# A change to a kernel

A Trainium2 kernel in raw Bass. Each change is traced through the code before it is run; then its result is given, and at the end why.

## The inputs

From the reference program:

~~~python
D_MODEL = 1024
BATCH = 1
SEQ = 512
DEPTH = 1
CHUNK = 64
QBLK = 128
N_MIXERS = 4
N_MEM = 256
ATT_HEADS = 16
ATT_HD = D_MODEL // ATT_HEADS
ML_HEADS = 4
ML_DK = D_MODEL // 2 // ML_HEADS
ML_DV = D_MODEL // ML_HEADS
GLA_HEADS = 4
GLA_DK = D_MODEL // 2 // GLA_HEADS
GLA_DV = D_MODEL // GLA_HEADS
GLA_RANK = 16
GLA_TAU = 16.0
XA_HEADS = 4
XA_HD = D_MODEL // XA_HEADS
D_FF = 2816
CONV_W = 3
DN_ALPHA = (2.0 * DEPTH) ** 0.25
DN_BETA = (8.0 * DEPTH) ** -0.25
LN_EPS = 1e-5
RMS_EPS = 1e-6
FOX_F_BIAS = 2.0
ML_F_BIAS = 3.0
SB_IN = 3 * D_MODEL
FOX_IN = 3 * D_MODEL + ATT_HEADS
ML_WIDTHS = [ML_HEADS * ML_DK, ML_HEADS * ML_DK, ML_HEADS * ML_DV, ML_HEADS * ML_DV, ML_HEADS, ML_HEADS]
GLA_WIDTHS = [GLA_HEADS * GLA_DK, GLA_HEADS * GLA_DK, GLA_HEADS * GLA_DV, GLA_HEADS * GLA_DV, GLA_RANK]
F32 = jnp.float32
DEPTH_2 = 2
N_A = DEPTH_2 // 2
N_B = DEPTH_2 - N_A
EPS = 1e-6
D_FF_2 = ((8 * D_MODEL + 3 * 256 - 1) // (3 * 256)) * 256
SSM_EXPAND = 2
CONV_W_2 = 4
def setup_inputs(seed=0):
    out = dict(first_inputs(seed))
    for name, value in second_inputs(seed + 1).items():
        if name != "x":
            out[name + "_2"] = value
    return out
def setup_inputs(seed=0):
    import zlib
    import numpy as np
    out = dict(_drawn_inputs(seed))
    spreads = {}
    factors = {'ffn_conv_b': 3.667, 'cmp_pos_k_2': 7.18}
    for name, (base, spread) in spreads.items():
        noise = np.random.default_rng([zlib.crc32(name.encode()), seed]).standard_normal(out[name].shape)
        drawn = base * np.exp(spread * noise) if base else spread * noise
        out[name] = __import__('jax').numpy.asarray(drawn.astype(out[name].dtype))
    for name, factor in factors.items():
        out[name] = (out[name] * factor).astype(out[name].dtype)
    return out
~~~

## The kernel

This version passes the check below. Parts that the changes do not touch are left out, as marked.

~~~python
from contextlib import ExitStack, contextmanager
import numpy as np
import concourse.bass as bass
from concourse import mybir
F32 = mybir.dt.float32
F32R = mybir.dt.float32r
BF16 = mybir.dt.bfloat16
ALU = mybir.AluOpType
ACT = mybir.ActivationFunctionType
AX = mybir.AxisListType
P = 128
SEQ, D = 512, 1024
TB = SEQ // P
KC = D // P
# ... lines 15 to 22 left out
KV, QG = 4, 4
N_CMP, CMP = 31, 32
# ... lines 25 to 28 left out
class Turns:
    def __init__(self):
        self.seen, self.turn, self.step = {}, None, {}
    def __call__(self, sem, n=1):
        self.seen[sem.name] = self.seen.get(sem.name, 0) + n
        value = self.seen[sem.name]
# ... lines 35 to 41 left out
        before = dict(self.seen)
# ... lines 43 to 118 left out
FREE0 = 4
# ... lines 120 to 127 left out
def build(nc, a, out):
    ctx = ExitStack()
    def sem(name):
        return ctx.enter_context(nc.semaphore(name))
# ... lines 132 to 134 left out
    def place(name, shape, dt=F32, at=None):
        size = int(np.prod(shape[1:])) * (2 if dt == BF16 else 4)
        offset = top[0] if at is None else at
        if at is None:
            top[0] += -(-size // 32) * 32
        return nc.alloc_sbuf_tensor_at(name, shape, dt, offset=offset)
# ... lines 141 to 145 left out
    acth = place("acth", [P, KC, SEQ], F32R)
    actl = place("actl", [P, KC, SEQ], F32R)
    h = place("h", [P, TB, D])
    ident = place("ident", [P, P])
# ... lines 150 to 175 left out
    ARENA = top[0]
    arena_end = 229368
    assert ARENA + 2 * FC * SEQ * 4 <= arena_end, (ARENA, arena_end)
    hid_h = place("hid_h", [P, FC, SEQ], F32R, at=ARENA)
    hid_l = place("hid_l", [P, FC, SEQ], F32R, at=ARENA + FC * SEQ * 4)
    o = ARENA
# ... lines 182 to 195 left out
    x_in = place("x_in", [P, 4, P], at=ARENA + 49152)
    o = ARENA + 69632
# ... lines 198 to 203 left out
    branch_n = place("branch_n", [P, TB, D], at=ARENA + 16384)
    square_n = place("square_n", [P, TB, D], at=ARENA + 32768)
    h_squares = place("h_squares", [P, D], at=ARENA)
    modulated = place("modulated", [P, 2, SEQ], at=ARENA + 8192)
    norm_diag = place("norm_diag", [P, TB, P], at=ARENA + 12288)
    gate_diag = place("gate_diag", [P, KC, P], at=WIDE)
    bct = place("bct", [P, 8, SEQ], at=ARENA)
    tok = place("tok", [P, SSM_G, TB, 512], at=ARENA + 16384)
    yh = place("yh", [P, DI // P, SEQ], F32R, at=ARENA + 16384)
    zt = place("zt", [P, DI // P, SEQ], at=ARENA + 49152)
    yl = place("yl", [P, DI // P, SEQ], F32R, at=ARENA + 49152)
    o = ARENA + 81920
# ... lines 216 to 241 left out
    o = ARENA
# ... lines 243 to 245 left out
    meml = place("meml", [P, KC, MEM], F32R, at=ARENA + 49152)
# ... lines 247 to 250 left out
    pxt = [place("pxt0", [P, MB, SEQ], at=o), place("pxt1", [P, MB, SEQ], at=ARENA)]; o += 4096
    o = ARENA
# ... lines 253 to 256 left out
    q_st = place("q_st", [P, QG, SEQ], F32R, at=o)
    v_st = place("v_st", [P, 2, TB, 2, 2, HD], F32R, at=o + 8192); o += 16384
    kdup_h = place("kdup_h", [P, 2 * KV, SEQ], F32R, at=o); o += 16384
    kcp = place("kcp", [P, 2, 16, KV * N_CMP], at=o)
# ... lines 261 to 265 left out
    pc = place("pc", [P, TB, 4 * QG, CMP], at=o)
    vb_g = place("vb_g", [P, QG * HD], at=o + 4096); o += 8192
    pnt_l = place("pnt_l", [P, CAUSAL], F32R, at=o - 3072)
    select = place("select", [P, 5, P], at=o); o += 2560
    hid_v = place("hid_v", [P, 2, KV, QG, CMP], at=o)
    vbd = place("vbd", [P, KV, QG * HD], at=o); o += 4096
    gates = place("gates", [P, TB, 48], at=COLS)
    nst = place("nst", [P, 2, 4, TB], at=o); o += 128
    assert o <= arena_end, (o, arena_end)
    kcph = [place(f"kcph{w}", [P, 16, KV * N_CMP], F32R, at=ARENA + 16384 * w) for w in range(2)]
    kcpl = place("kcpl", [P, 2, 16, KV * N_CMP], F32R, at=ARENA + 49152)
    rotary = place("rotary", [P, 2, SEQ], at=WIDE)
    rotary_q = place("rotary_q", [P, 2, SEQ], at=ARENA)
    rot_q = place("rot_q", [P, 2, 2, SEQ], at=ARENA + 4096)
    w_gate_h = place("w_gate_h", [P, KC, 48], F32R, at=WIDE)
    w_gate_l = place("w_gate_l", [P, KC, 48], F32R, at=WIDE + 1536)
# ... lines 282 to 287 stand in the diff
    w2k = place("w2k", [P, 2, 2, HD], at=WIDE + 7168)
    cst2 = place("cst2", [P, 4, TB * 4 * QG], at=WIDE + 7168)
    kcmp = place("kcmp", [P, KV, CMP], at=SUFFIX)
    SCORE_BANK = (4, 2, 0, 2)
    T_STRIPS = {3: 0, 2: 512, 0: 896, 1: 1024}
    def query_head(n):
        return (n // 2) ^ 1
    ROUNDS = ([(0, t) for t in range(4)], [(1, 1), (1, 2), (1, 3), (3, 3)], [(2, 2), (2, 3)])
    ROUND_STRIPS = ((0,), (1, 3), (2,))
    S_STRIPS = {0: 0, 1: 512, 3: 896, 2: 1024}
    ps = ctx.enter_context(nc.psum_tensor("ps", [P, 8, 512], F32))
# ... lines 299 to 301 left out
    marks = sem("marks")
    bank_free = sem("bank_free")
# ... lines 304 to 310 left out
    turned_hi = sem("turned_hi")
# ... lines 312 to 314 left out
    act_step = sem("act_step")
# ... lines 316 to 381 left out
    pool_step = sem("pool_step")
    out_done = sem("out_done")
    nsa_in = sem("nsa_in")
    dup_ready = sem("dup_ready")
    dup_free = sem("dup_free")
    hid_padded = sem("hid_padded")
    blocks_hi = sem("blocks_hi")
    blocks_lo = sem("blocks_lo")
    rot_in = sem("rot_in")
    rot_sin = sem("rot_sin")
# ... lines 392 to 397 stand in the diff
    v_hi = sem("v_hi")
    rot_hi = sem("rot_hi")
    gate_w = sem("gate_w")
    rotary_in = sem("rotary_in")
    gate_hi = sem("gate_hi")
    gate_lo = sem("gate_lo")
    gates_kept = sem("gates_kept")
    gates_turned = sem("gates_turned")
    c_scores = sem("c_scores")
    c_args = sem("c_args")
# ... lines 408 to 488 left out
    def _(sp_q):
        turns = Turns()
# ... lines 491 to 502 left out
        def token_loads(halves, w, c0, kc=KC):
            units = -(-kc // 4)
            with turns.loop(sp_q, halves, {unit_ready: units}) as i:
# ... lines 506 to 515 left out
        def program():
# ... lines 517 to 549 left out
            sp_q.wait_ge(rot_free, 2 * KV + QG)
# ... lines 551 to 571 left out
    def _(pe):
        turns = Turns()
        def product3(o, lh, ll, rh, rl, start, stop):
            nc.tensor.matmul(o, ll, rh, start=start, stop=False, skip_group_check=True)
            nc.tensor.matmul(o, lh, rl, start=False, stop=False, skip_group_check=True)
            return nc.tensor.matmul(o, lh, rh, start=False, stop=stop, skip_group_check=True)
        def banks_out(free=bank_free):
            pe.wait_ge(free, turns.seen.get(free.name, 0) + FREE0)
        def turns_out():
            pe.wait_ge(turned_free, turns.seen.get("turned_free", 0) + 4)
        def feature_turn(ah, al, n=SEQ, free=bank_free, behind=None):
            for u in range(2):
                pe.wait_ge(unit_ready, SLOTS + turns(unit_ready))
                wh = whi[:, u, :].rearrange("p (k c) -> p k c", k=KC)
                wl = wlo[:, u, :].rearrange("p (k c) -> p k c", k=KC)
                for j in range(2):
                    pe.wait_ge(free, turns(free))
                    for k in range(KC):
                        c = slice(P * j, P * j + P)
                        last = product3(ps[:, 2 * u + j, 0:n], wh[:, k, c], wl[:, k, c], ah[:, k, 0:n],
                                        al[:, k, 0:n], k == 0, k == KC - 1)
                    last.then_inc(marks, 1)
                    if behind and (u, j) in behind:
                        behind[u, j]()
# ... lines 596 to 610 left out
        def first_turn(before, turn, bank_wait):
            base = turns.seen[before.name]
            for half in range(2):
# ... lines 614 to 616 left out
                for u in range(2):
                    if half == 0:
                        pe.wait_ge(unit_ready, SLOTS + turns(unit_ready))
                    wh = whi[:, u, :].rearrange("p (k c) -> p k c", k=KC)
                    wl = wlo[:, u, :].rearrange("p (k c) -> p k c", k=KC)
# ... lines 622 to 637 left out
        def first_pair(before, turn, free=bank_free):
# ... lines 639 to 645 left out
        def token_half(ah, al, kc, nt, free, before_unit=None):
            units = -(-kc // 4)
            for u in range(units):
# ... lines 649 to 651 left out
                wh = whi[:, u % 2, :].rearrange("p (k c) -> p k c", c=512)
                wl = wlo[:, u % 2, :].rearrange("p (k c) -> p k c", c=512)
                k0, nk = unit_chunks(kc, u)
                for t in range(nt):
                    if u == 0:
                        pe.wait_ge(free, turns(free) + FREE0 - nt)
# ... lines 658 to 666 left out
        def last_half(ah, al, kc, free, turn=None):
            units = -(-kc // 4)
            a, b = units - 2, units - 1
            def block(u, t, mark):
# ... lines 671 to 673 left out
                wh = whi[:, u % 2, :].rearrange("p (k c) -> p k c", c=512)
                wl = wlo[:, u % 2, :].rearrange("p (k c) -> p k c", c=512)
# ... lines 676 to 713 left out
        def token_pairs(halves, ah, al, kc=KC, nt=TB, free=bank_free):
# ... lines 715 to 733 left out
        def stick_breaking():
# ... lines 735 to 849 left out
            token_half(acth, actl, KC, TB, bank_free, before_unit=early_scores)
# ... lines 851 to 861 left out
        def head_scores(hd):
            if hd == 0:
                pe.wait_ge(turned_free, turns.seen["turned_free"] + 4)
            for t in range(TB):
                bank = SCORE_BANK[hd] + t // 2
                if t % 2 == 0:
                    if hd == 1:
                        pe.wait_ge(bank_free, turns.seen["bank_free"] + bank + 1)
# ... lines 870 to 877 left out
        def head_turn(hd):
# ... lines 879 to 881 left out
            for m in range(MB):
                for t in range(TB):
                    last = nc.tensor.transpose(ps[:, 4 + m, P * t:P * t + P], px[:, hd % 2, t, P * m:P * m + P],
                                               ident[:])
# ... lines 886 to 916 left out
        def gated_ffn(turn=None):
# ... lines 918 to 920 left out
            def gated_pairs(pairs):
                with turns.loop(pe, pairs, {unit_ready: 2, hid_value: 2}):
                    for u in range(2):
                        pe.wait_ge(unit_ready, SLOTS + turns(unit_ready))
                        wh = whi[:, u, :].rearrange("p (k c) -> p k c", k=KC)
                        wl = wlo[:, u, :].rearrange("p (k c) -> p k c", k=KC)
                        for j in range(2):
                            if u == 0:
                                pe.wait_ge(hid_value, turns(hid_value) - 2 + HID0)
                            for k in range(KC):
                                c = slice(P * j, P * j + P)
                                last = product3(ps[:, 2 * u + j, :], wh[:, k, c], wl[:, k, c], acth[:, k, :],
                                                actl[:, k, :], k == 0, k == KC - 1)
# ... lines 934 to 936 left out
            pe.wait_ge(hid_value, turns.seen["hid_value"] + HID0)
            token_product(hid_h, hid_l, FC, branch_out, turn, rows=True, before_unit=hidden_units(FC))
        def value_units():
            for u in range(2):
                pe.wait_ge(unit_ready, SLOTS + turns(unit_ready))
                wh = whi[:, u, :].rearrange("p (k c) -> p k c", k=KC)
                wl = wlo[:, u, :].rearrange("p (k c) -> p k c", k=KC)
                for t in range(TB):
                    if u == 0:
                        pe.wait_ge(bank_free, turns(bank_free))
                    c = slice(P * t, P * t + P)
                    for k in range(KC):
                        last = product3(ps[:, t, 256 * u:256 * u + 256], acth[:, k, c], actl[:, k, c], wh[:, k, :],
                                        wl[:, k, :], u == 0 and k == 0, k == KC - 1)
# ... lines 951 to 953 left out
        def rotate_chunk(c, mats):
            pe.wait_ge(rot_in, turns(rot_in, 2))
            for keep, move in mats:
                if rotated[0] >= 4:
                    pe.wait_ge(rot_free, rotated[0] - 3)
                o = ps[:, 4 + rotated[0] % 4, :]
                nc.tensor.matmul(o, keep, rot_t[:, c % 2, 0, :], start=True, stop=False)
                nc.tensor.matmul(o, move, rot_t[:, c % 2, 1, :], start=False, stop=True).then_inc(rot_ready, 1)
                rotated[0] += 1
        def rotate_query(c):
            pe.wait_ge(rot_in, turns(rot_in))
            pe.wait_ge(rot_sin, c + 1)
            if c < 4:
                pe.wait_ge(bank_free, turns.seen["bank_free"] + c + 1)
            else:
                pe.wait_ge(rot_free, 2 * KV + c - 3)
            o = ps[:, c % 4, :]
            nc.tensor.matmul(o, ident[:], rot_q[:, c % 2, 0, :], start=True, stop=False)
            nc.tensor.matmul(o, select[:, 4, :], rot_q[:, c % 2, 1, :], start=False, stop=True).then_inc(rot_ready, 1)
            rotated[0] += 1
        def duplicates(first):
            for n in range(first, first + KV):
                if n >= 4:
# ... lines 977 to 983 stand in the diff
                    turn_block(2 * w + u, None, norm_diag)
                    if (w, u) == (0, 0):
                        banks_out()
                    if u == 0:
                        pe.wait_ge(blocks_lo, w + 1)
# ... lines 989 to 1003 stand in the diff
            for c in range(2):
                nc.tensor.matmul(ps[:, 4, 0:P], w2k[:, c, :, :], hid_k[:, c, :, :], start=c == 0, stop=c == 1)
            for g in range(KV):
                for c in range(2):
                    last = nc.tensor.matmul(ps[:, 5, HD * g:HD * g + HD],
                                            hid_v[:, c, g, :, :], w2v[:, c, :],
                                            start=g == 0 and c == 0, stop=c == 1, skip_group_check=True)
            last.then_inc(cmp_ready, 1)
        def gate_products():
            pe.wait_ge(gate_lo, 1)
            for k in range(KC):
                last = product3(ps[0:48, 4, :], w_gate_h[:, k, :], w_gate_l[:, k, :], acth[:, k, :], actl[:, k, :],
                                k == 0, k == KC - 1)
            last.then_inc(gates_raw, 1)
        def gates_turn():
            pe.wait_ge(gates_kept, 1)
            for t in range(TB):
                last = nc.tensor.transpose(ps[:, 5, 48 * t:48 * t + 48], gates_t[0:48, P * t:P * t + P],
                                           ident[0:48, 0:48])
            last.then_inc(gates_turned, 1)
        def compressed_weights(part):
# ... lines 1025 to 1028 left out
            for c in range(4):
                if part:
                    pe.wait_ge(bank_free, turns.seen["bank_free"] + c + 1)
                for side in range(2):
                    half = slice(HD * side, HD * side + HD)
# ... lines 1034 to 1040 left out
        def turn_compressed(part):
            pe.wait_ge(c_probs, part + 1)
            for g in (2 * part, 2 * part + 1):
                for tb in range(TB):
                    last = nc.tensor.transpose(ps[:, 4 + g, P * tb:P * tb + P], pc[:, tb, QG * g:QG * g + QG, :],
                                               ident[:])
                last.then_inc(c_turned, 1)
        def nsa_attention():
# ... lines 1049 to 1059 left out
            def strip_outputs(n, strips):
# ... lines 1061 to 1063 left out
                for sb in strips:
# ... lines 1065 to 1067 left out
                    product3(ps[0:rows, 6 + pair, P * sb:SEQ], *v, pnt_h[:, off:off + m], pnt_l[:, off:off + m],
                             n % 4 == 0 and sb == 0, False)
            def round_taken(ahead):
                before = turns.seen.get("n_lo", 0) + ahead
# ... lines 1072 to 1075 left out
            def group(g, final):
                for n in range(2 * QG):
                    if n + 1 == QG:
                        pe.wait_ge(q_in[1], turns(q_in[1], 64))
                    if n + 1 < 2 * QG:
# ... lines 1081 to 1089 left out
                    if n == QG + 1:
                        pe.wait_ge(n_taken, turns(n_taken))
                    for r, blocks in enumerate(ROUNDS):
                        if n:
                            strip_outputs(n - 1, ROUND_STRIPS[r])
                        if n == QG and r == 2:
# ... lines 1096 to 1098 left out
                        for b, (sb, tb) in enumerate(blocks):
# ... lines 1100 to 1102 left out
                            last = nc.tensor.transpose(ps[:, 4 + (3 * n + r) % 2, P * b:P * b + P],
                                                       pn[:, n % 2, off:off + P], ident[:])
                        last.then_inc(n_turned, 1)
                for r in range(3):
                    strip_outputs(2 * QG - 1, ROUND_STRIPS[r])
# ... lines 1108 to 1115 left out
        def turn_chunks():
            for j in range(4):
                pe.wait_ge(convolved, turns(convolved))
                pe.wait_ge(tok_free, turns(tok_free))
                for t in range(TB):
                    last = nc.tensor.transpose(ps[:, 4 + j, P * t:P * t + P], conv4[:, j, P * t:P * t + P], ident[:])
                last.then_inc(tok_turned, 1)
        def gates_and_sums():
            pe.wait_ge(wdt_lo, 1)
            pe.wait_ge(tok_free, turns.seen["tok_free"] + 4)
            for k in range(KC):
                last = product3(ps[0:SSM_H, 4, :], wdt_h[:, k, :], wdt_l[:, k, :], acth[:, k, :], actl[:, k, :],
# ... lines 1128 to 1151 left out
            for t in range(TB):
                last = nc.tensor.transpose(ps[0:2 * SSM_H, 7, P * t:P * t + P],
                                           acs[:, t, :, :].rearrange("p n h -> p (n h)"), ident[:])
            last.then_inc(acs_turned, 1)
            feature_turn(acth, actl)
# ... lines 1157 to 1171 left out
        def head_rows(hd):
            n = ROW_USERS.index(("head", hd))
            row_slot_free(n)
            for kb in (0, 1, 3, 2):
                bank, c0, _, w = decay_strip(n % 2, kb)
                nc.tensor.matmul(ps[:, bank, c0:c0 + w], pick[:, hd:hd + 1].to_broadcast([P, P]), acs_t[:, P * kb:SEQ],
                                 start=kb != 3, stop=False, skip_group_check=True)
            for kb, twice in ((0, 1), (1, 2), (2, 1)):
                bank, c0, _, w = decay_strip(n % 2, kb)
                blocks = ps[:, bank, :].rearrange("p (b c) -> p b c", c=P)[:, 0:1 + 3 * (twice - 1):3, :]
                last = nc.tensor.matmul(blocks, causal_b[:], ident_b[:].unsqueeze(1).to_broadcast([P, twice, P]),
                                        start=False, stop=True, skip_group_check=True)
            last.then_inc(acs_rows, 1)
        def pair_output(pair):
# ... lines 1186 to 1191 left out
            for kb in range(TB):
                for part in range(2):
                    for side in range(2):
                        hd, half = 2 * pair + side, slice(HD * side, HD * side + HD)
# ... lines 1196 to 1239 left out
        def params_turned():
            pe.wait_ge(params, 16 * N_PARAMS)
            pe.wait_ge(turned_free, turns(turned_free))
            for t in range(4):
                last = nc.tensor.transpose(ps[:, 4, P * t:P * t + P], x_in[:, t, :], ident[:])
            last.then_inc(turned, 1)
        banks_out()
        feature_turn(acth, actl, behind={(0, 1): params_turned})
        feature_pairs(3, acth, actl)
        token_pairs(1, acth, actl)
# ... lines 1250 to 1256 left out
        token_product(acth, actl, KC, h_sum, summed)
        first_pair(h_sum, summed)
        banks_out()
        feature_turn(acth, actl, behind={(0, 1): lambda: head_scores(0)})
        cross_attention()
        banks_out()
        token_product(acth, actl, KC, h_sum, summed,
                      before_unit=lambda u: pe.wait_ge(heads_free, 4 * u + 4))
        first_pair(h_sum, summed, conv_done)
        feature_pairs(FC // 2 - 1, acth, actl, free=conv_done)
# ... lines 1267 to 1270 left out
        feature_pairs(3, acth, actl, free=conv_done, behind={(0, 0): turn_chunks}, extra=tok_steps, out=False)
        feature_pairs(1, acth, actl, free=conv_done, behind={(0, 0): turn_chunks}, extra=tok_steps, out=False)
        feature_pairs(1, acth, actl, free=conv_done, out=False)
        gates_and_sums()
        scan()
        ssm_out()
        gated_ffn(scaled)
        first_pair(branch_out, scaled)
        banks_out()
# ... lines 1280 to 1288 stand in the diff
        rotate_query(1)
        compressed_weights(1)
        rotate_query(2)
        rotate_query(3)
        turn_compressed(0)
        rotate_query(4)
        rotate_query(5)
        turn_compressed(1)
        rotate_query(6)
        rotate_query(7)
# ... lines 1299 to 1303 left out
        token_product(acth, actl, KC, branch_out, scaled, rows=True)
        gated_ffn()
    @block.scalar
    def _(act):
        turns = Turns()
        def split(slot):
            act.wait_ge(raw_full[slot], turns(raw_full[slot], 16))
            nc.scalar.activation(whi[:, slot, :], raw[:, slot, :], ACT.Copy).then_inc(hi_ready, 1)
        PAIR = {marks: 4, raw_full[0]: 16, raw_full[1]: 16}
        def feature_copies(pairs, dst, scale=1.0, n=SEQ):
            with turns.loop(act, pairs, PAIR) as i:
                for u in range(2):
                    for j in range(2):
                        act.wait_ge(marks, turns(marks))
                        nc.scalar.activation(dst[:, 4 * i + 2 * u + j, 0:n], ps[:, 2 * u + j, 0:n], ACT.Copy,
                                             scale=scale).then_inc(bank_free, 1)
                    split(u)
        def token_splits(halves, kc=KC, nt=TB):
            units = -(-kc // 4)
            with turns.loop(act, halves, {marks: units - 1 + nt, raw_full[0]: 8 * units, raw_full[1]: 8 * units}):
# ... lines 1324 to 1326 left out
        def turned_hi_block(dst, t):
            for j in range(2):
                act.wait_ge(turned, turns(turned))
                nc.scalar.activation(dst[:, 4 * j:4 * j + 4, P * t:P * t + P], in_chunks(ps[:, 4 + (2 * t + j) % 4, :]),
                                     ACT.Copy).then_inc(turned_hi, 1)
            turns(turned_free, 2)
        def turned_his(dst, blocks=TB, chunks=KC):
            for r in range(blocks * chunks // 4):
                t, j = divmod(r, chunks // 4)
                act.wait_ge(turned, turns(turned))
                nc.scalar.activation(dst[:, 4 * j:4 * j + 4, P * t:P * t + P],
                                     ps[:, 4 + r % 4, :].rearrange("p (c q) -> p c q", c=4), ACT.Copy) \
                    .then_inc(turned_hi, 1)
            turns(turned_free, blocks * chunks // 4)
        def modulated_block(hi, t, gain, shift, chunks=KC):
            for j in range(chunks // 4):
# ... lines 1343 to 1357 left out
                nc.scalar.activation(hi[:, 4 * j:4 * j + 4, P * t:P * t + P],
                                     temporary.rearrange("p (c q) -> p c q", c=4), ACT.Copy).then_inc(turned_hi, 1)
# ... lines 1360 to 1362 left out
        def norm_factors(t):
# ... lines 1364 to 1367 left out
            nc.scalar.activation(norm_diag[:, t, :], ident[:], ACT.Copy, scale=norm_rstd[:, t:t + 1]) \
# ... lines 1369 to 1401 left out
        def load_gb(n):
            act.dma_start(gb[:, 0, :], a["ln_g"][0:1, n, :].to_broadcast([P, D])).then_inc(gb_in, 16)
            act.dma_start(gb[:, 1, :], a["ln_b"][0:1, n, :].to_broadcast([P, D])).then_inc(gb_in, 16)
        def stick_breaking():
            PARTS = (slice(0, 1024), slice(1024, PAIR_COLS))
            EARLY_PARTS = (slice(0, 1024), slice(1024, 2048), slice(2048, PAIR_COLS))
# ... lines 1408 to 1451 left out
            for pair in range(KC + 1):
# ... lines 1453 to 1467 left out
                if pair:
                    act.wait_ge(o_ready, pair)
                    nc.scalar.activation(acth[:, pair - 1, :], ps[:, 7, :], ACT.Copy).then_inc(evac_hi, 1)
# ... lines 1471 to 1489 left out
        def query_pairs():
            feature_copies(1, qx, 1.0 / 16)
            for u in range(2):
                for j in range(2):
                    act.wait_ge(marks, turns(marks))
                    nc.scalar.activation(qx[:, 4 + 2 * u + j, :], ps[:, 2 * u + j, :], ACT.Copy, scale=1.0 / 16) \
                        .then_inc(bank_free, 1)
# ... lines 1497 to 1499 left out
        def cross_attention():
            def turned_probs(hd):
                for m in range(MB):
# ... lines 1503 to 1505 left out
                    nc.scalar.activation(pxt[hd % 2][:, m, :], ps[:, 4 + m, :], ACT.Copy).then_inc(probs_copied, 1)
            def high(hd):
                for c in range(2):
                    act.wait_ge(heads_out, 2 * hd + c + 1)
                    nc.scalar.activation(acth[:, 2 * hd + c, :], ps[:, 6 + c, :], ACT.Copy).then_inc(evac_hi, 1)
# ... lines 1511 to 1521 left out
        def conv_ffn():
            turns(h_ready, 2 * TB)
            with turns.loop(act, FC // 2, PAIR | {hid_ready: 2, conv_done: 4, hid_value: 2}) as i:
# ... lines 1525 to 1533 left out
                for j in range(2):
                    act.wait_ge(conv_done, FREE0 + turns(conv_done))
# ... lines 1536 to 1538 left out
                for j in range(2):
                    act.wait_ge(hid_value, HID0 + turns(hid_value))
                    nc.scalar.activation(hid_h[:, 2 * i + j, :], conv_t[:, j, :], ACT.Copy).then_inc(evac_hi, 1)
                act.wait_ge(hid_ready, turns(hid_ready, 2))
        def branch_blocks(kc, home, squares, last=False, following=None):
# ... lines 1544 to 1554 left out
            for t in range(TB):
                act.wait_ge(marks, turns(marks))
                nc.scalar.activation(part(t, 0), in_chunks(ps[:, t, :]), ACT.Copy).then_inc(branch_out, 1)
            split(1)
            for t in range(TB):
                act.wait_ge(branch_out, FREE0 + turns(branch_out))
# ... lines 1561 to 1586 left out
        def load_gain(name, layer):
            act.dma_start(gb[:, 1, :], a[name][layer:layer + 1, :].to_broadcast([P, D])).then_inc(gb_in, 16)
        def modulation(gain, shift):
            return (lambda c: gains[:, gain, c:c + 1]), (lambda c: modv[:, shift + c:shift + c + 1])
        def gated_ffn(layer, last=False, following=None):
            with turns.loop(act, FC // 2, PAIR | {hid_ready: 2, hid_value: 2}) as i:
                for j in range(2):
                    act.wait_ge(marks, turns(marks))
                    nc.scalar.activation(conv_t[:, j, :], ps[:, j, :], ACT.Silu).then_inc(gated, 1)
# ... lines 1596 to 1598 left out
                for j in range(2):
                    act.wait_ge(hid_value, HID0 + turns(hid_value))
                    nc.scalar.activation(hid_h[:, 2 * i + j, :], conv_t[:, j, :], ACT.Copy).then_inc(evac_hi, 1)
# ... lines 1602 to 1604 left out
        def conv_pairs(pairs, first, to_tokens):
            with turns.loop(act, pairs, PAIR | {conv_done: 4, tok_turned: 4 * to_tokens}) as i:
# ... lines 1607 to 1616 left out
                for b in range(4):
                    act.wait_ge(conv_done, FREE0 + turns(conv_done))
                    nc.scalar.activation(conv4[:, b, :], conv4[:, b, :], ACT.Silu).then_inc(convolved, 1)
                split(1)
                if to_tokens:
                    for b in range(4):
                        act.wait_ge(tok_turned, turns(tok_turned))
                        nc.scalar.activation(tok[:, bass.ds(i, 1), :, P * b:P * b + P].rearrange("p g t f -> p (g t) f"),
                                             ps[:, 4 + b, :].rearrange("p (t f) -> p t f", t=TB), ACT.Copy) \
                            .then_inc(tok_free, 1)
        def mamba():
# ... lines 1628 to 1630 left out
            for n, name in enumerate(("ssm_dt_bias_2", "ssm_a_log_2", "ssm_d_2")):
                act.dma_start(heads[:, n, :], a[name].to_broadcast([P, SSM_H])).then_inc(heads_in, 16)
            conv_pairs(4, 0, True)
            act.wait_ge(wdt_in, 16)
            nc.scalar.activation(wdt_h[:], wdt[:], ACT.Copy).then_inc(wdt_hi, 1)
# ... lines 1636 to 1642 left out
            nc.scalar.activation(dt_t[0:SSM_H, :], ps[0:SSM_H, 4, :], ACT.Copy).then_inc(dt_kept, 1)
            for i in range(4):
                for u in range(2):
                    for j in range(2):
                        act.wait_ge(marks, turns(marks))
                        nc.scalar.activation(zt[:, 4 * i + 2 * u + j, :], ps[:, 2 * u + j, :], ACT.Silu) \
                            .then_inc(bank_free, 1)
# ... lines 1650 to 1655 left out
                    if (i, u) == (3, 0):
                        act.wait_ge(acs_turned, 1)
                        nc.scalar.activation(acs_t[0:2 * SSM_H, :], ps[0:2 * SSM_H, 7, :], ACT.Copy).then_inc(acs_hi, 1)
        def scan():
            def group_copies(g):
# ... lines 1661 to 1664 left out
                for kb, w in ((0, 512), (1, 512), (2, 256)):
                    bank, c0, off, _ = decay_strip(n % 2, kb)
                    last = nc.scalar.activation(cbm[:, g % 2, off:off + w], ps[:, bank, c0:c0 + w], ACT.Copy)
# ... lines 1668 to 1690 left out
            def high(c):
                act.wait_ge(y_full, c + 1)
                nc.scalar.activation(yh[:, c, :], zt[:, c, :], ACT.Copy).then_inc(y_hi, 1)
# ... lines 1694 to 1712 left out
                    root(step // 4 - 1)
                for c in highs.get(step, ()):
                    high(c)
        def rotated_out(dst, banks, first=0):
            for b in range(first, first + banks):
                act.wait_ge(rot_ready, turns(rot_ready))
                n = turns.seen["rot_ready"] - 1
                nc.scalar.activation(dst[:, b, :], ps[:, 4 + n % 4, :], ACT.Copy).then_inc(rot_hi, 1)
        def blocks():
# ... lines 1722 to 1742 stand in the diff
                nc.scalar.activation(q_u[:, 4 * pair + b, :], ps[:, b, :], ACT.Copy, scale=0.125).then_inc(bank_free, 1)
                if b % 2 and (pair, b) != (1, 3):
                    split(b // 2)
                behind(b)
        def compressed_exps(part):
            act.wait_ge(c_args, part + 1)
            x = pc[:, :, 8 * part:8 * part + 8, :]
            nc.scalar.activation(x, x, ACT.Exp).then_inc(c_exps, 1)
        def gate_weights(b):
# ... lines 1752 to 1756 left out
            if b == 1:
                act.wait_ge(gate_w, 16)
                nc.scalar.activation(w_gate_h[:], w_gate[:], ACT.Copy).then_inc(gate_hi, 1)
                compressed_exps(0)
            if b == 2:
                act.wait_ge(gates_raw, 1)
                act.wait_ge(gate_lo, 1)
                nc.scalar.activation(gates_t[0:48, :], ps[0:48, 4, :], ACT.Copy).then_inc(gates_kept, 1)
# ... lines 1765 to 1768 left out
        def rotated_queries(first):
            for c in (first, first + 1):
                act.wait_ge(rot_ready, turns(rot_ready))
                nc.scalar.activation(acth[:, c, :], ps[:, c % 4, :], ACT.Copy).then_inc(rot_hi, 1)
        def turned_weights(part):
            for g in (2 * part, 2 * part + 1):
                act.wait_ge(c_turned, g + 1)
                nc.scalar.activation(pct[:, g, :], ps[:, 4 + g, :], ACT.Copy).then_inc(c_copied, 1)
        def nsa_attention():
# ... lines 1778 to 1785 left out
            def group(g, final):
                strips = tuple(T_STRIPS)
                for n in range(2 * QG):
                    more = n + 1 < 2 * QG or not final
                    if more:
                        job_exps((n + 1) % (2 * QG), strips[:3])
                    for r, blocks in enumerate(ROUNDS):
                        if r == 1 and more:
                            job_exps((n + 1) % (2 * QG), strips[3:])
                        act.wait_ge(n_turned, turns(n_turned))
                        w = P * len(blocks)
                        nc.scalar.activation(pnt_h[:, 512 * r:512 * r + w], ps[:, 4 + (3 * n + r) % 2, 0:w],
                                             ACT.Copy).then_inc(n_hi, 1)
                    if n in (QG, 2 * QG - 1):
                        act.wait_ge(n_outs, turns(n_outs))
                        pair = int(n > QG)
                        nc.scalar.activation(acth[:, 2 * g + pair, :], ps[:, 6 + pair, :], ACT.Copy) \
# ... lines 1803 to 1807 left out
        act.dma_start(ident[:], a["c_ident"]).then_inc(ident_in, 16)
        act.wait_ge(pool_step, 2)
        nc.scalar.activation(small[:, 63:64], neg_half[:, 0:1], ACT.Copy)
# ... lines 1811 to 1813 left out
        for u in range(2):
            for j in range(2):
                act.wait_ge(marks, turns(marks))
                nc.scalar.activation(q_t[:, 2 * u + j, :], ps[:, 2 * u + j, :], ACT.Copy, scale=0.125) \
                    .then_inc(bank_free, 1)
            split(u)
            if u == 0:
                act.wait_ge(turned, turns(turned))
                nc.scalar.activation(cols[:], ps[:, 4, :], ACT.Copy).then_inc(turned_hi, 1)
                turns(turned_free)
                act.wait_ge(c_in, 16)
                nc.scalar.activation(c_row[:], c_row[:], ACT.Silu).then_inc(c_ready, 1)
# ... lines 1826 to 1857 left out
        for t in range(TB):
            act.wait_ge(marks, turns(marks))
            nc.scalar.activation(v_h[:, t, :], ps[:, t, :], ACT.Copy).then_inc(v_hi, 1)
        split(1)
        compression(*modulation(1, 48))
# ... lines 1863 to 1874 left out
        branch_blocks(KC, by_row(branch_n), by_row(square_n)[0], following=modulation(3, 72))
        gated_ffn(1, last=True)
    @block.vector
    def _(dve):
        turns = Turns()
# ... lines 1880 to 1911 left out
        def token_banks(halves, take, kc=KC, nt=TB, mods=0, col=0):
            units = -(-kc // 4)
            with turns.loop(dve, halves, {marks: units - 1 + nt, hi_ready: units} | mod_steps(mods)) as i:
# ... lines 1915 to 1920 left out
                for t in range(nt):
                    dve.wait_ge(marks, turns(marks))
                    take(i, t).then_inc(bank_free, 1)
# ... lines 1924 to 1952 left out
        def residual_norm(low_block, kc=KC, mods=0, col=0):
            units = -(-kc // 4)
            def block_sum(i, t):
# ... lines 1956 to 1959 left out
                dve.wait_ge(h_sum, FREE0 + turns(h_sum))
# ... lines 1961 to 1999 left out
        def stick_breaking():
# ... lines 2001 to 2032 left out
            def value_bank(t):
                dve.wait_ge(marks, turns(marks))
                nc.vector.tensor_copy(v_s[:, t, 512:1024], ps[:, t, :]).then_inc(bank_free, 1)
# ... lines 2036 to 2056 left out
            for pair in range(KC + 1):
# ... lines 2058 to 2065 left out
                if pair:
                    dve.wait_ge(evac_hi, turns(evac_hi))
                    lo_part(actl[:, pair - 1, :], ps[:, 7, :], acth[:, pair - 1, :]).then_inc(o_free, 1)
# ... lines 2069 to 2100 left out
        def cross_attention():
            def low(hd):
                for c in range(2):
                    dve.wait_ge(evac_hi, turns(evac_hi))
                    lo_part(actl[:, 2 * hd + c, :], ps[:, 6 + c, :], acth[:, 2 * hd + c, :]).then_inc(heads_free, 1)
# ... lines 2106 to 2119 left out
        def conv_pairs_of_ffn(pairs, first, mods):
            with turns.loop(dve, pairs, {hi_ready: 2, taps: 4, dve_step: 4, gated: 2, evac_hi: 2,
# ... lines 2122 to 2140 left out
                dve.wait_ge(conv_done, FREE0 + turns(conv_done, 4))
# ... lines 2142 to 2161 left out
        def branch_norm(gate, kc, home, low_block=None):
            units = -(-kc // 4)
            part, row = home
            def whole(t):
# ... lines 2166 to 2168 left out
                dve.wait_ge(branch_out, FREE0 + turns(branch_out))
# ... lines 2170 to 2327 left out
        def query_out(c):
            dve.wait_ge(rot_hi, turns(rot_hi))
            lo_part(actl[:, c, :], ps[:, c % 4, :], acth[:, c, :]).then_inc(rot_free, 1)
# ... lines 2331 to 2344 left out
        def compression():
            for t in range(TB):
                scaled(1, 48)(t)
                split(t % 2)
            turns(marks, 6)
            keys = kv8[:, 4:8, :]
            rotate_in(keys, 0, rotary)
            rotate_in(keys, 1, rotary)
            dve.wait_ge(blocks_lo, 2)
            rotate_out(0, 2, kdup_h, kdup_l)
            split(0)
            rotate_in(keys, 2, rotary)
            rotate_out(1, 2, kdup_h, kdup_l)
            rotate_in(keys, 3, rotary)
            rotate_out(2, 2, kdup_h, kdup_l)
            split(1)
            rotate_out(3, 2, kdup_h, kdup_l)
            dve.wait_ge(cmp_ready, 1)
            nc.vector.tensor_copy(kcmp[:], ps[:, 4, 0:P].rearrange("p (g c) -> p g c", g=KV))
            same = cmp_mask[:, TB * CMP:].unsqueeze(2).to_broadcast([P, QG, HD])
            for g in range(KV):
                last = nc.vector.tensor_tensor(vbd[:, g, :].rearrange("p (h d) -> p h d", h=QG),
                                               ps[:, 5:6, HD * g:HD * g + HD].to_broadcast([P, QG, HD]), same, ALU.mult)
            last.then_inc(cmp_kept, 1)
            split(0)
            turns(marks, 8)
# ... lines 2371 to 2445 left out
        dve.sem_inc(bank_free, FREE0)
        dve.sem_inc(h_sum, FREE0)
        dve.sem_inc(conv_done, FREE0)
        dve.sem_inc(branch_out, FREE0)
# ... lines 2450 to 2458 left out
        nc.vector.tensor_copy(ident_b[:], ident[:]).then_inc(set_up, 1)
# ... lines 2460 to 2509 left out
        for w in range(2):
            dve.wait_ge(blocks_hi, w + 1)
            lo_part(kcpl[:, w, :, :], kcp[:, w, :, :], kcph[w][:]).then_inc(blocks_lo, 1)
        split(0)
        for t in range(TB):
            dve.wait_ge(v_hi, t + 1)
            lo_part(v_l[:, t, :], ps[:, t, :], v_h[:, t, :]).then_inc(bank_free, 1)
# ... lines 2517 to 2550 left out
    def _(pool):
        turns = Turns()
# ... lines 2553 to 2618 left out
        pool.dma_start(c_row[:], a["c_2"].to_broadcast([P, D])).then_inc(c_in, 16)
# ... lines 2620 to 2630 left out
        pool.dma_start(c_row[:], c_line[:].to_broadcast([P, D])).then_inc(c_in, 16)
# ... lines 2632 to 2645 left out
        pool.dma_start(c_row[:], c_line[:].to_broadcast([P, D])).then_inc(c_in, 16)
# ... lines 2647 to 2664 left out
        with turns.loop(pool, KV, {n_taken: 2, v_in: 2, n_fac: 8}) as g:
            for n in range(2 * QG):
                pool.wait_ge(n_fac, turns(n_fac))
                nc.gpsimd.tensor_tensor(pn[:, n % 2, T_STRIPS[0]:T_STRIPS[0] + P],
                                        pn[:, n % 2, T_STRIPS[0]:T_STRIPS[0] + P],
                                        nst[:, n % 2, 3, 0:1].to_broadcast([P, P]), ALU.mult).then_inc(n_scaled, 1)
# ... lines 2671 to 2709 left out
~~~

## The check

Each version is built for the chip and then run in the instruction-level simulator with its race detector on. The run must end, and the outputs must be finite and agree with the reference within bounds. A version can fail by a data race, a semaphore race, a deadlock, NaN or inf, wrong values, a read of memory that it has not written, or a refusal by the build. The simulator fills memory that was never written with NaN and refuses most reads of bytes that still belong to an earlier tile. The race detector takes semaphore waits and drains, with what follows from them, as order. Queue order serves between TensorE's matmuls and transposes, except in the row-tile case below; on another engine it does not order a compute instruction's write after an earlier compute instruction's read, whatever the distance. It also counts as data races, when nothing orders them, two engines on one PSUM bank and 32-partition quadrant, reads included; two matmuls from different row tiles of one tiling mode into one bank and quadrant; and two Pool instructions in which different Q7 cores both read or both write the same 16 partitions, the cores being counted from each operand's start partition. A wait on an engine's compute instruction covers its earlier compute instructions. Most reads of SBUF or PSUM bytes last written under another tensor's name are refused, padding included.

## Change 1, to the kernel above

~~~diff
--- before.py
+++ after.py
@@ -282,6 +282,7 @@
     gates_t = place("gates_t", [P, SEQ], at=WIDE + 3072)
     pct = place("pct", [P, KV, SEQ], at=WIDE)
     hid_k = place("hid_k", [P, 2, KV, CMP], at=WIDE + 4096)
+    hid_rows = place("hid_rows", [P, 2, 256], at=ARENA + 14336)
     w2v = place("w2v", [P, 2, HD], at=WIDE + 5120)
     w_gate = place("w_gate", [P, KC, 48], at=WIDE + 4096)
     cmp_mask = place("cmp_mask", [P, TB * CMP + QG], at=WIDE + 6144)
@@ -392,6 +393,7 @@
     rot_ready = sem("rot_ready")
     rot_free = sem("rot_free")
     cmp_ready = sem("cmp_ready")
+    hid_turned = sem("hid_turned")
     cmp_kept = sem("cmp_kept")
     gates_raw = sem("gates_raw")
     gates_ready = sem("gates_ready")
@@ -977,7 +979,15 @@
                     pe.wait_ge(dup_free, n - 3)
                 nc.tensor.matmul(ps[:, 4 + n % 4, :], select[:, n % 2, :], kv8[:, n // 2, :], start=True, stop=True) \
                     .then_inc(dup_ready, 1)
+        def hidden_turn(w, rows_kept):
+            pe.wait_ge(bank_free, rows_kept)
+            n = KV * N_CMP
+            for j in range(2):
+                last = nc.tensor.transpose(ps[:, 2 * w + 1, n * j:n * j + n], hid_rows[0:n, w, P * j:P * j + P],
+                                           ident[0:n, 0:n])
+            last.then_inc(hid_turned, 1)
         def compression():
+            kept = turns.seen["bank_free"] + FREE0
             pe.wait_ge(dup_free, 2 * KV)
             for w in range(2):
                 for u in range(2):
@@ -989,15 +999,15 @@
                     pe.wait_ge(unit_ready, SLOTS + turns(unit_ready))
                     wh = whi[:, u, :].rearrange("p (k c) -> p k c", k=KC)
                     wl = wlo[:, u, :].rearrange("p (k c) -> p k c", k=KC)
-                    for j in range(2):
-                        for k in range(KC):
-                            c = slice(P * j, P * j + P)
-                            last = product3(ps[:, 2 * w + j, 0:KV * N_CMP], wh[:, k, c], wl[:, k, c],
-                                            kcph[w][:, KC * u + k, :], kcpl[:, w, KC * u + k, :],
-                                            u == 0 and k == 0, u == 1 and k == KC - 1)
-                        if u == 1 or j == 1:
-                            last.then_inc(marks, 1)
+                    for k in range(KC):
+                        last = product3(ps[0:KV * N_CMP, 2 * w, 0:256], kcph[w][:, KC * u + k, :],
+                                        kcpl[:, w, KC * u + k, :], wh[:, k, :], wl[:, k, :],
+                                        u == 0 and k == 0, u == 1 and k == KC - 1)
+                    last.then_inc(marks, 1 + u)
+                    if (w, u) == (1, 0):
+                        hidden_turn(0, kept + 1)
             turns(bank_free, 4)
+            return kept + 3
             turns_out()
         def compressed_heads():
             pe.wait_ge(rot_free, rotated[0])
@@ -1280,9 +1290,13 @@
         pe.wait_ge(nsa_in, 16 * NSA_PARAMS)
         feature_turn(acth, actl, behind={(0, 1): lambda: duplicates(0), (1, 1): lambda: duplicates(KV)})
         value_units()
-        compression()
+        rows_kept = compression()
         halves = [(select[:, half, :], select[:, 2 + half, :]) for half in range(2)]
-        feature_turn(acth, actl, behind={(c // 2, c % 2): lambda c=c: rotate_chunk(c, halves) for c in range(4)})
+        def rotate_behind(c):
+            if c == 0:
+                hidden_turn(1, rows_kept)
+            rotate_chunk(c, halves)
+        feature_turn(acth, actl, behind={(c // 2, c % 2): lambda c=c: rotate_behind(c) for c in range(4)})
         feature_turn(acth, actl, behind={(0, 0): compressed_heads, (0, 1): lambda: compressed_weights(0),
                                          (1, 0): gate_products, (1, 1): gates_turn})
         rotate_query(0)
@@ -1722,21 +1736,29 @@
             for w in range(2):
                 act.wait_ge(dup_free, KV * w + KV)
                 nc.scalar.activation(kcph[w][:], kcp[:, w, :, :], ACT.Copy).then_inc(blocks_hi, 1)
+        def hidden_columns(w):
+            act.wait_ge(hid_turned, w + 1)
+            n = KV * N_CMP
+            for j in range(2):
+                x = ps[:, 2 * w + 1, n * j:n * j + n].rearrange("p (g c) -> p g c", g=KV)
+                if w:
+                    x = x.unsqueeze(2).to_broadcast([P, KV, QG, N_CMP])
+                last = nc.scalar.activation(hid_v[:, j, :, :, 0:N_CMP] if w else hid_k[:, j, :, 0:N_CMP], x, ACT.Copy)
+            last.then_inc(bank_free, 1)
         def compression(gain, shift):
             act.wait_ge(hid_padded, 2)
             for w in range(2):
                 modulated_block(acth, 2 * w, gain, shift)
                 act.wait_ge(marks, turns(marks))
                 split(0)
+                if w:
+                    hidden_columns(0)
                 modulated_block(acth, 2 * w + 1, gain, shift)
-                for j in range(2):
-                    act.wait_ge(marks, turns(marks))
-                    x = ps[:, 2 * w + j, 0:KV * N_CMP].rearrange("p (g c) -> p g c", g=KV)
-                    if w:
-                        x = x.unsqueeze(2).to_broadcast([P, KV, QG, N_CMP])
-                    nc.scalar.activation(hid_v[:, j, :, :, 0:N_CMP] if w else hid_k[:, j, :, 0:N_CMP], x, ACT.Silu) \
-                        .then_inc(bank_free, 1)
+                act.wait_ge(marks, turns(marks, 2))
+                nc.scalar.activation(hid_rows[0:KV * N_CMP, w, :], ps[0:KV * N_CMP, 2 * w, 0:256], ACT.Silu) \
+                    .then_inc(bank_free, 1)
                 split(1)
+            hidden_columns(1)
         def query_copies(pair, behind):
             for b in range(4):
                 act.wait_ge(marks, turns(marks))
~~~

### Trace

**Step 1. Hunks in order.**
1. New SBUF tensor `hid_rows` [P, 2, 256] at ARENA+14336.
2. New semaphore `hid_turned`.
3. New PE `hidden_turn`, which transposes rows into bank 2w+1; `kept` is recorded at the head of `compression`.
4. The compression products swap operands: one bank (2w), 124 partitions, 256 columns; `marks` rises by 1+u. `hidden_turn(0, kept + 1)` follows (w,u)=(1,0). `return kept + 3` is put between `turns(bank_free, 4)` and `turns_out()`.
5. The caller keeps `rows_kept`, and `rotate_behind` runs `hidden_turn(1, rows_kept)` before chunk 0.
6. ACT: new `hidden_columns`; Silu goes to `hid_rows`, and Copy moves the columns into `hid_k`/`hid_v`.

**Step 2. Space of `hid_rows`.** Its size is 2·256·4 = 2048 bytes, ARENA+14336 to ARENA+16384. `kcph0` takes ARENA to ARENA+7936, `modulated` +8192 to +12288, `norm_diag` +12288 to +14336 (4·128·4 = 2048), and `kcph1` starts at +16384. `rot_q` ends at +12288. The region is exactly the hole after `norm_diag`. `hid_h` and `bct` cover it but belong to other phases. Some placements at ARENA are left out, so a clash with one of them cannot be excluded; none is visible. ACT writes rows 0:124 under this name before PE reads rows 0:124.

**Step 3. Shapes and values.** `kcph[w][:, KC * u + k, :]` is [128,124] stationary and `wh[:, k, :]` is [128,256] moving, since 2048/8 = 256. The output [124,256] fits one 2 KiB bank. product3's first two terms pair low with high on each side, so swapping the pairs gives the transposed sum. Each transpose takes [124,128] with `ident[0:n, 0:n]` to [128,124], at columns 0 and 124. Each one's start clears status bits in the bank, not data, as the Trainium skill's PSUM page states, so the first half survives. Element (p, g·31+c) equals the old layout. Copying after Silu gives the same values as Silu of the old block.

**Step 4. `marks`.** The old count per w was 1 (u=0) and 2 (u=1). The new one is 1, then one increment of 2. ACT waits `turns(marks)` for M+1, then `turns(marks, 2)` for M+3. DVE's `turns(marks, 6)` still matches 2·3. The skill's overview names an increment of 1 for compute semaphores; whether the builder objects to 2 is not shown. This leaves a small doubt.

**Step 5. `bank_free` and deadlock.** Let S be the value in `seen` at the head; `kept` = S+4, the same level `banks_out()` awaits at (0,0). ACT releases in order: rows 0 gives S+5, columns 0 S+6, rows 1 S+7, columns 1 S+8. `hidden_turn(0)` waits for S+5, rows 0 being kept. `hidden_turn(1)` waits for kept+3 = S+7, rows 1 being kept. Columns 0 needs `hid_turned` 1, which PE raises after (1,0); ACT has already seen that unit's mark. Columns 1 needs `hid_turned` 2, raised behind (0,0) of the next `feature_turn`. That part's bank 0 needs S+5, and bank 3, at (1,1), needs S+8, after `hidden_turn(1)`. No cycle appears. Bank 1 is rewritten only after S+6, bank 2 after S+7. The PSUM banks 0 to 3 are in order.

**Step 6. The statement after the return.** `return kept + 3` stands before `turns_out()`, so `pe.wait_ge(turned_free, turns.seen.get("turned_free", 0) + 4)` is no longer issued. What did it order? At that point PE has issued `turn_block(3)` into banks 4 to 7; ACT's `modulated_block(acth, 3, ...)` and DVE's `scaled(1, 48)(3)` consume it and write columns 384:512 of `acth` and `actl`. Two things follow PE's return: writes into banks 4 to 7 by `rotate_chunk`, and the `feature_turn` that reads all of `acth` and `actl`.

**Step 7. Banks 4 to 7 first.** `rotate_chunk(0)` now comes after `hidden_turn(1)`, whose S+7 follows ACT's `modulated_block` for block 3. It also waits on `rot_in`; the DVE calls `rotate_in(keys, 0, rotary)` after all four `scaled`. If that call raises `rot_in` (its body is left out), the bank reuse is ordered. So the bank hazard is probably covered elsewhere.

**Step 8. The reads of `acth` and `actl`.** These start before any `behind` call. At (0,0) `feature_turn` waits for only two things, then issues products with `ah[:, k, 0:n]`, n = 512.

The first is `unit_ready`. The weights use two slots. In DVE's loop `scaled(1, 48)(t); split(t % 2)`, the splits at t = 0, 1 refill for (1,0) and (1,1), and t = 2, slot 0, fills this feature unit 0; t = 3 fills unit 1. So the wait covers DVE only up to the t = 2 split, before `scaled(1, 48)(3)`. On ACT, that unit's `split(0)` in w = 1 precedes `hidden_columns(0)` and `modulated_block(acth, 3, ...)`.

The second is `bank_free`: `turns(bank_free)` is S+5, met by rows 0 in the w = 0 pass, long before block 3.

Could PE's own earlier waits help? At (1,1), `turn_block(3)` produces the block, and the products there wait for unit (1,1), split at t = 1, and read `kcph`/`kcpl`. Parts of `turn_block` are left out, but it cannot wait for the consumers of its own output. `if u == 0: pe.wait_ge(blocks_lo, w + 1)` says nothing about block 3.

So PE's (0,0) matmuls read `acth[:, k, 384:512]` while ACT's Copy into it is unordered, and likewise `actl` against DVE. The wait S+7 comes only behind (0,0), after those 24 matmuls. This is a data race in SBUF; the values read there may also be the previous contents.

**Step 9. Remaining places.** `hid_k` and `hid_v` are read in `compressed_heads` in the second `feature_turn`, after the (1,1) wait S+8 in the first, so they are ordered. `hid_rows` w = 0 and w = 1 are separate columns, so no reuse arises.

**Step 10. Forecast.** The transposed computation, counts and banks hold. The unreachable `turns_out()` removes the only order between block 3 of `acth`/`actl` and the following products. Wrong values could also come of it, but the race detector should report the unordered access first. A refusal of the increment by 2 is a remote alternative. A data race is forecast.

Verdict before the run: it fails with a data race (chance of passing: 5 in 100).

### Result

The version failed with a data race.

~~~text
RaceCondition: Single-core race (core 0)
READ(acth_52) without proper synchronization with prior op WRITE(acth_52) which is Activation instruction #902, but this READ is only synchronized with Activation instructions through #895.
Prior Instruction I-12090 : ACT Activation wait:S[act_step]>=34 out=[dt.float32r@acth_52_set+384:[[4096, 128], [512, 4], [1, 128]]] in=[dt.float32@modulated_99_set:[[1024, 128], [1, 512]], 0, 1, 0] func=ActivationFunctionType.Copy  update:S[turned_hi]++1
Current Instruction I-7841 :  PE Matmult wait:S[bank_free]>=77 out=[dt.float32@ps_set:[[4096, 128], [1, 512]]] in=[dt.float32r@acth_52_set:[[4096, 128], [1, 512]], dt.float32r@wlo_51_set:[[4096, 128], [1, 128]]] start_tensor_calc=True stop_tensor_calc=False tile_size=(128, 128) tile_position=(0, 0) 
~~~

## Trying a fix

Steps 6 and 8 found this fault. Activation instruction I-12090 writes `acth_52` from column 384, block 3, and raises `turned_hi`; PE's I-7841 reads `acth_52` after only `bank_free` >= 77. The repair must make `turns_out()` run before `compression` returns, so the `return` moves behind it.

~~~diff
--- before.py
+++ after.py
@@ -1008,6 +1008,6 @@
                         hidden_turn(0, kept + 1)
             turns(bank_free, 4)
+            turns_out()
             return kept + 3
-            turns_out()
         def compressed_heads():
             pe.wait_ge(rot_free, rotated[0])
~~~

PE again waits for the four `turned_free` releases of block 3 before the products read `acth` and `actl`. Those releases need ACT's and DVE's block 3 work, which needs only marks and `hidden_turn(0)`, all issued earlier, so no cycle is added. The returned count is unchanged. What remains is a fault that the race hid: a left-out placement over `hid_rows`, the increment of 2 on `marks`, or a left-out reader of the second `marks` count. Chance of passing: 80 in 100.

The patched version passed the check.

The run confirms that running `turns_out()` before the return is enough; it passed the check, though the patched version was not run on a chip. The patch cures the fault and gives up no part of the change.

Three phrases need correction. "after only `bank_free` >= 77": a `unit_ready` wait precedes it. "the four `turned_free` releases of block 3": a block has two (`for j in range(chunks // 4)`). "needs only marks and `hidden_turn(0)`": ACT's copy also waits for `act_step`, and ACT's `split(0)` before it waits for `raw_full[0]`.

## Why change 1 failed

A read on another engine needs a wait that covers the write, as the check's race detector requires; of ACT's own work, an earlier level of `bank_free` orders only what ACT did before raising it. Before the change, `turns_out()` was the last statement of `compression` and ran, so `feature_turn` began after the turned blocks were released.

The results could be wrong on a chip too: the Trainium skill's architecture page says engines run in parallel and synchronize only through semaphores, so stale `acth` columns can enter the products.

The trace in hindsight. The forecast was right, by the true cause, found in steps 6 and 8.

One false step: step 6, "`turn_block(3)` into banks 4 to 7". A block holds 8 chunks, four of 128 columns to a bank, so block 3 fills two banks (likely 6 and 7). The finding does not rest on it. Step 10 also says too much with "the only order": for `acth` that holds only for the products at (0,0), since `hidden_turn(1)` behind them waits for S+7, which ACT raises after its block 3 copies.

Steps 2 and 7 leaned on left-out lines: placements at ARENA, and the body of `rotate_in`. Step 8's refill order also leaned on unprinted splits. The patched version keeps `hid_rows` and the `marks` increment of 2, which settles the doubts of steps 2 and 4 for the check.

To carry over. When a change adds a `return` to a helper that emits instructions, check whether any wait stands below it, and follow what that wait ordered, operand reads as well as bank reuse.
